# Two-layer trunk of differential attention, gated spatial mixing and convolutional feed-forward

A Trainium2 kernel in Tile, and a series of changes to it. Each change is traced through the code, then its result is given.

Each of two layers normalises the residual `hT`, projects it to queries, keys, values and gates, runs causal differential attention and a spatial gating unit, and adds their output projection; a gated feed-forward part with short convolutions follows, and a last norm ends the kernel. Matrix operands are split into a high and a low F32R part, and their partial products accumulate in one-bank PSUM tiles of the tags `mm`, `sc` and `tr`. The attention loop works on twelve units (four heads, three blocks of query rows) as a software pipeline, while the generator `products()` is advanced a few steps per iteration with `run(steps, n)`. Reads of finished banks are queued in `due`, one entry per step. Semaphores follow from the tiles' reads and writes, and inside the pinned region `pin` also chains the calls that go through it, engine by engine, in the order of the code.

## The inputs

The reference program's inputs, by name, type and shape:

~~~text
x: float32 [1, 512, 1024]
positions: int32 [1, 512]
attn_norm: float32 [2, 1024]
w_in: float32 [2, 1024, 2560]
sgu_v_norm: float32 [2, 512]
sgu_w_spatial: float32 [2, 4, 128, 128]
sgu_b_spatial: float32 [2, 4, 128]
lambda_q1: float32 [2, 64]
lambda_k1: float32 [2, 64]
lambda_q2: float32 [2, 64]
lambda_k2: float32 [2, 64]
subln_gain: float32 [2, 128]
w_out: float32 [2, 1024, 1024]
ffn_norm: float32 [2, 1024]
w_up: float32 [2, 1024, 5632]
conv_w: float32 [2, 3, 5632]
conv_b: float32 [2, 5632]
w_down: float32 [2, 2816, 1024]
final_norm: float32 [1024]
~~~

## The kernel

This version passes the check below. Parts that the changes do not touch are left out, as marked.

~~~python
import math
from collections import deque
from contextlib import ExitStack
from functools import partial
import numpy as np
import concourse.bass as bass
import concourse.tile as tile
from concourse import mybir
from concourse._compat import with_exitstack
from concourse.masks import make_identity
F32 = mybir.dt.float32
F32R = mybir.dt.float32r
BF16 = mybir.dt.bfloat16
I32 = mybir.dt.int32
AF = mybir.ActivationFunctionType
ALU = mybir.AluOpType
PSUM = bass.MemoryType.PSUM
P = 128
S = 512
D = 1024
KD = D // P
NT = S // P
DEPTH = 2
D_SGU = 512
NG = 4
NH = 4
HD = 64
ROT = 16
HALF = ROT // 2
D_FF = 2816
NF = D_FF // P
EPS = 1e-6
THETA = 500000.0
FF_SPLIT = (12, 10)
BLOCKS = ((0, 1), (2,), (3,))
HEAD_LATE = 5
MIX_AT = (4, 7, 9, 10)
NEG = -1e30
C_AN = 0
C_FN = C_AN + DEPTH * KD
C_LN = C_FN + DEPTH * KD
C_CW = C_LN + KD
C_CB = C_CW + DEPTH * 2 * NF * 3
C_SL = C_CB + DEPTH * 2 * NF
C_VN = C_SL + DEPTH
N_PAR = C_VN + DEPTH * NG
def _pieces():
    out, rest = [], 2.0 * math.pi
    for _ in range(4):
        e = math.floor(math.log2(rest))
        q = 2.0 ** (e - 11)
        c = math.floor(rest / q) * q
        out.append(c)
        rest -= c
    return out
TWO_PI = _pieces()
MAGIC = 1.5 * 2.0**23
@with_exitstack
def trunk(ctx: ExitStack, tc, a, out):
    nc = tc.nc
    pool = lambda name, bufs, **kw: ctx.enter_context(tc.tile_pool(name=name, bufs=bufs, **kw))
# ... lines 62 to 71 left out
    def slot(name):
        return sp.tile([P, S], F32R, tag="s", name=name)
    def fslot(name):
        return sp.tile([P, S], F32, tag="s", name=name)
    def tmp(name, n=S):
        return tp.tile([P, 514], F32, tag="t", name=name)[:, :n]
    def mm_bank(name):
        return ps_mm.tile([P, S], F32, tag="mm", name=name)
    def sc_bank(name):
        return ps_sc.tile([P, S], F32, tag="sc", name=name)
    def tr_bank(name):
        return ps_tr.tile([P, S], F32, tag="tr", name=name)
# ... lines 84 to 86 left out
    def pin(i):
        if pinned[0]:
            i = i.ins
            if i.engine in last:
                tc.add_manual_dep(i, last[i.engine], order, reason="order")
            last[i.engine] = i.name
    class Ordered:
        def __init__(self, engine):
            self.engine = engine
        def __getattr__(self, op):
            return lambda *args, **kw: pin(getattr(self.engine, op)(*args, **kw))
# ... lines 98 to 100 left out
    hT = [cp.tile([P, S], F32, tag=f"hT{m}", name=f"hT{m}") for m in range(KD)]
    par = cp.tile([P, N_PAR], F32, name="par")
    nc.scalar.dma_start(out=par[:, :C_CW], in_=a["par"][:, :C_CW])
    warm = cp.tile([P, 1], F32, name="warm")
    dve.memset(warm, 0.0)
    act.activation(warm, warm, AF.Sin)
    zeros = cp.tile([P, S], BF16, name="zeros")
# ... lines 108 to 125 left out
    AHEAD = [2]
    def block(i):
        while len(loaded) <= min(i + AHEAD[0], len(specs) - 1):
            j = len(loaded)
            wide = isinstance(specs[j], list)
            n = 1024 if wide else specs[j].shape[-1]
            if j >= len(specs) - 6:
                loaded.append(kept(j, n))
                continue
            raw = wp.tile([P, 1024], F32, tag="raw", name=f"raw{j}")[:, :n]
            h = wp.tile([P, 1024], F32R, tag="wh", name=f"wh{j}")[:, :n]
            lo = wp.tile([P, 1024], F32R, tag="wl", name=f"wl{j}")[:, :n]
            queue = sync if j < 6 else nc.sync
            if wide:
                for at, half in enumerate(specs[j]):
                    o = raw.rearrange("p (k i c) -> p i k c", k=2, i=2)[:, at]
                    queue.dma_start(out=o, in_=half.rearrange("p (k c) -> p k c", k=2))
            else:
                queue.dma_start(out=raw, in_=specs[j])
            i_l = j % (len(specs) // DEPTH)
            if 10 <= i_l < 20:
                act.activation(lo, raw, AF.Identity, scale=-1.0)
                nc.gpsimd.dma_start(out=lo, in_=raw.bitcast(F32R), accum_op=ALU.add)
                act.copy(h, raw)
                loaded.append((h, lo))
                continue
            act.copy(h, raw)
            eng = gps if (j > 6 and i_l != 27 if i_l < 28 else j % 3 == 1) else dve
            for c in range(0, n, S) if eng is gps else (0,):
                c = slice(c, min(n, c + S) if eng is gps else n)
                eng.tensor_sub(lo[:, c], raw[:, c], h.bitcast(F32)[:, c])
            loaded.append((h, lo))
        return loaded[i]
    def opening():
        first = []
        for m in range(KD):
            sync.dma_start(out=hT[m], in_=a["xT"][m])
            r, h, lo = fslot(f"or{m}"), slot(f"oh{m}"), slot(f"ol{m}")
            for i, half in enumerate(specs[m // 2]):
                sync.dma_start(out=r[:, i * 256 : i * 256 + 256], in_=half[:, m % 2 * 256 : m % 2 * 256 + 256])
            first.append((h, lo))
            def halved(c):
                dve.tensor_copy(h[:, c], r[:, c])
                dve.tensor_sub(lo[:, c], r[:, c], h.bitcast(F32)[:, c])
            if m == 0:
                halved(slice(0, 256))
            norm.scaled(m)
            if m == 0:
                halved(slice(256, S))
            if m > 0:
                act.copy(h, r)
                dve.tensor_sub(lo, r, h.bitcast(F32))
            norm.squared(m)
            if m > 0:
                for _ in range(2):
                    next(rotary)
            if m == 5:
                loaded.extend([None] * 4)
                AHEAD[0] = 0
                block(4)
# ... lines 186 to 189 left out
    def kept(j, n):
        raw = wp.tile([P, 1024], F32, tag="raw", name=f"raw{j}")[:, :n]
# ... lines 192 to 201 left out
    def next_block():
        nxt[0] += 1
        return block(nxt[0] - 1)
    def feat_step(banks, x, w, col, first, last):
        (xh, xl), (h, lo) = x, w
        for j, b in enumerate(banks):
            c = slice(col + j * P, col + j * P + P)
            mm(b, h[:, c], xh, start=first, stop=False)
            mm(b, h[:, c], xl, start=False, stop=False)
            mm(b, lo[:, c], xh, start=False, stop=last)
    def feat_gemm(banks, xs):
        for k, x in enumerate(xs):
            if k % 4 == 0:
                w = next_block()
            feat_step(banks, x, w, k % 4 * 256, k == 0, k == len(xs) - 1)
            yield
    def tok_step(outs, x, w, first, last):
        (xh, xl), (h, lo) = x, w
        for t, o, opens, closes in outs:
            ts = slice(t * P, (t + 1) * P)
            mm(o, xh[:, ts], h, start=first and opens, stop=False)
            mm(o, xh[:, ts], lo, start=False, stop=False)
            mm(o, xl[:, ts], h, start=False, stop=last and closes)
    def tok_gemm(banks, xs):
        outs = [(t, banks[t // 2][:, t % 2 * 256 : t % 2 * 256 + 256], t % 2 == 0, t % 2 == 1) for t in range(NT)]
        for k, x in enumerate(xs):
            if k % 4 == 0:
                h, lo = next_block()
            c = slice(k % 4 * 256, (k % 4 + 1) * 256)
            tok_step(outs, x, (h[:, c], lo[:, c]), k == 0, k == len(xs) - 1)
            yield
    def tok_wide(banks, xs, ws=None):
        for k, x in enumerate(xs):
            if ws:
                w = ws[k]
            else:
                if k % 2 == 0:
                    h, lo = next_block()
                c = slice(k % 2 * S, k % 2 * S + S)
                w = h[:, c], lo[:, c]
            if ws and k == 0:
                for c in (slice(0, 256), slice(256, S)):
                    outs = [(t, b[:, c], c.start == 0, False) for t, b in enumerate(banks)]
                    tok_step(outs, x, [p[:, c] for p in w], True, False)
                    yield
                continue
            for t in (0, 2):
                tok_step([(t + i, banks[t + i], True, True) for i in range(2)], x, w, k == 0, k == len(xs) - 1)
                yield
    def run(steps, n=None):
        for i, _ in enumerate(steps):
            if due:
                due.popleft()()
            if i + 1 == n:
                break
    due = deque()
    def nothing():
        pass
    def flush():
        while due:
            due.popleft()()
    ident = cp.tile([P, P], F32, name="ident")
    make_identity(nc, ident)
    mask = cp.tile([P, S], F32, name="mask")
    gps.memset(mask, 0.0)
# ... lines 267 to 270 left out
    CT = cp.tile([P, S], F32, name="CT")
    ST = cp.tile([P, S], F32, name="ST")
    wides = []
    def rotary_tables():
        W = NT * HALF
        posf = sm.tile([P, NT], F32, tag="posf", name="posf", bufs=1)
# ... lines 277 to 279 left out
        T = lambda n: sm.tile([P, W], F32, tag=n, name=n, bufs=1)
# ... lines 281 to 288 left out
        def turns(name, unit):
            k = T(name)
            v.tensor_scalar(k, r, 1.0 / (2.0 * math.pi) / unit, MAGIC, op0=ALU.mult, op1=ALU.add)
            yield
            v.tensor_scalar(k, k, MAGIC, unit, op0=ALU.subtract, op1=ALU.mult)
            yield
            return k
        def less(k, c):
            v.scalar_tensor_tensor(r, k, -TWO_PI[c], r, op0=ALU.mult, op1=ALU.add)
            yield
# ... lines 299 to 324 left out
        for nm, src, dst, fill in (("c", cs, CT, 1.0), ("s", sn, ST, 0.0)):
            wide = tp.tile([P, 514], F32, tag="t", name=f"wide{nm}")[:, :S]
# ... lines 327 to 345 left out
    SHUF = [(i + HALF if i < HALF else i - HALF if i < ROT else i) for i in range(32)]
    def rsqrt(x, n, name):
        y = sm.tile([P, n], F32, tag=f"rs{n}", name=name, bufs=4)
        t = sm.tile([P, n], F32, tag=f"rt{n}", name=f"{name}t", bufs=2)
        v = nc.vector
        v.tensor_scalar(y.bitcast(I32), x.bitcast(I32), -0.5, 1597463007.0, op0=ALU.mult, op1=ALU.add)
        v.tensor_scalar(x, x, -0.5, None, op0=ALU.mult)
        for _ in range(3):
            v.tensor_mul(t, x, y)
            v.tensor_mul(t, t, y)
            v.scalar_tensor_tensor(y, t, 1.5, y, op0=ALU.add, op1=ALU.mult)
        return y
    class Norm:
        def __init__(self, tag, gcol):
            self.tag, self.gcol = tag, gcol
            self.acc = lp.tile([P, S], F32, tag="acc", name=f"acc_{tag}", bufs=1)
            self.parts = []
        def feed(self, m):
            self.scaled(m)
            self.squared(m)
        def scaled(self, m):
            g = par[:, self.gcol + m : self.gcol + m + 1]
            h = slot(f"gh{m}_{self.tag}")
            lo = slot(f"gl{m}_{self.tag}")
            act.activation(h, hT[m], AF.Identity, scale=g)
            dve.scalar_tensor_tensor(lo, hT[m], g, h.bitcast(F32), op0=ALU.mult, op1=ALU.subtract)
            self.parts.append((h, lo))
        def squared(self, m):
            sq = self.acc if m == 0 else tmp(f"sq{m}_{self.tag}")
            act.activation(sq, hT[m], AF.Square)
            if m > 0:
                (dve if m == KD - 1 or self.tag == "a0" else gps).tensor_add(self.acc, self.acc, sq)
        def sums(self):
            bank = tr_bank(f"ss_{self.tag}")
            for t in range(NT):
                transpose(bank[:, t * P : (t + 1) * P], self.acc[:, t * P : (t + 1) * P], ident)
            ss = sm.tile([P, NT], F32, tag="ss", name=f"ss_{self.tag}", bufs=2)
            dve.reduce_sum(ss, bank.rearrange("p (t d) -> p t d", t=NT), axis=mybir.AxisListType.X)
            nc.vector.tensor_scalar(ss, ss, 1.0 / D, EPS, op0=ALU.mult, op1=ALU.add)
            self.rcol = rsqrt(ss, NT, f"rcol_{self.tag}")
        def rows(self):
            rb = tr_bank(f"sr_{self.tag}")
            for t in range(NT):
                transpose(
                    rb[:, t * P : (t + 1) * P], self.rcol[:, t : t + 1].to_broadcast([P, P]), ident
                )
            self.rstd = lp.tile([P, S], F32, tag="rstd", name=f"rstd_{self.tag}")
            nc.scalar.copy(self.rstd, rb)
    def split(name, src, eng=None):
        h, lo = slot(f"{name}h"), slot(f"{name}l")
        act.copy(h, src)
        (eng or dve).tensor_sub(lo, src, h.bitcast(F32))
        return h, lo
    posi = sm.tile([P, NT], I32, tag="posi", name="posi", bufs=1)
    nc.scalar.dma_start(out=posi, in_=a["pos"])
    invf = sm.tile([P, HALF], F32, tag="invf", name="invf", bufs=1)
# ... lines 402 to 407 left out
    for l in range(DEPTH):
# ... lines 409 to 412 left out
        bsb = lp.tile([P, NG, P], F32, tag="bsb", name=f"bsb{l}")
        sync.dma_start(out=bsb, in_=a["b_s"][l].partition_broadcast(P))
        wsp = tmp(f"wsp{l}").rearrange("p (g q) -> p g q", g=NG)
        sync.dma_start(out=wsp, in_=a["w_sT"][l])
        def small():
            lpr = sm.tile([P, 2, HD], F32, tag="lpr", name=f"lpr{l}", bufs=1)
            dve.tensor_mul(lpr, lamv[:, 0::2, :], lamv[:, 1::2, :])
            lsum = sm.tile([P, 2], F32, tag="lsum", name=f"lsum{l}", bufs=1)
            dve.reduce_sum(lsum, lpr, axis=mybir.AxisListType.X)
            act.activation(lsum, lsum, AF.Exp)
            nlam = sm.tile([P, 1], F32, tag="nlam", name=f"nlam{l}", bufs=2)
            dve.tensor_sub(nlam, lsum[:, 1:2], lsum[:, 0:1])
            dve.tensor_scalar(nlam, nlam, -lam_init, None, op0=ALU.add)
            sgain = sm.tile([P, 1], F32, tag="sgain", name=f"sgain{l}", bufs=2)
            dve.tensor_scalar(sgain, par[:, C_SL + l : C_SL + l + 1], 1.0 - lam_init, None, op0=ALU.mult)
            return nlam, sgain
        ws = lp.tile([P, NG, 2, P], F32R, tag="ws", name=f"ws{l}")
        def spatial():
            gps.affine_select(
                out=wsp, in_=wsp, compare_op=ALU.is_ge, fill=0.0, base=0,
                pattern=[[0, NG], [1, P]], channel_multiplier=-1,
            )
            act.copy(ws[:, :, 0], wsp)
            gps.tensor_sub(ws[:, :, 1], wsp, ws.bitcast(F32)[:, :, 0])
        qs, ks = [None] * NH, [None] * NH
        va = [lp.tile([P, NH, 2, P], F32R, tag=f"va{t}", name=f"va{t}_{l}") for t in range(NT)]
        scale = HD**-0.5
        def rope(banks, store, at, name):
            t1, sh = [None, None], [None, None]
            def turn(j):
                sh[j] = tmp(f"{name}{l}_{at + j}sh")
                dve.stream_shuffle(sh[j], banks[j], SHUF)
                t1[j] = tmp(f"{name}{l}_{at + j}t1")
                dve.tensor_mul(t1[j], banks[j], Cr)
                eng = dve if name == "k" and at + j == 0 else gps
                eng.tensor_mul(sh[j], sh[j], Sr)
                eng.tensor_add(t1[j], t1[j], sh[j])
            def part(j):
                store[at + j] = split(f"{name}{l}_{at + j}", t1[j])
            return [partial(turn, 0), partial(turn, 1), partial(part, 0), partial(part, 1)]
        later = deque()
        def query_banks(hp):
            return [mm_bank(f"q{2 * hp + j}_{l}") for j in range(2)]
        def queries(hp):
            banks = query_banks(hp)
            yield from feat_gemm(banks, xs)
            turned = rope(banks, qs, 2 * hp, "q")
            due.extend(turned[:2] + [nothing] * 2 + turned[2:])
# ... lines 461 to 469 left out
        def values(hp):
            banks = [mm_bank(f"va{b}_{hp}_{l}") for b in range(2)]
            yield from tok_gemm(banks, xs)
            def view(t):
                src = banks[t // 2][:, t % 2 * 256 : t % 2 * 256 + 256].rearrange("p (h d) -> p h d", h=2)
                return src, va[t][:, 2 * hp : 2 * hp + 2], norm.rcol[:, t : t + 1]
            def high(t):
                src, dst, r = view(t)
                act.activation(dst[:, :, 0], src, AF.Identity, scale=r)
            def low(t):
                src, dst, r = view(t)
                dve.scalar_tensor_tensor(
                    dst[:, :, 1], src, r, dst.bitcast(F32)[:, :, 0], op0=ALU.mult, op1=ALU.subtract
                )
            due.extend([
                lambda: (high(0), high(1)), lambda: (low(0), low(1), high(2), high(3)), lambda: (low(2), low(3)),
            ])
        vg, us, ya, ys = [None] * NT, [None] * NG, [None] * NH, [None] * NG
        def gate_work(banks):
            gs = sm.tile([P, NT * NG], F32, tag="gs", name=f"gs{l}", bufs=1)
            vts, sqs = [None] * NT, [None] * NT
            r = []
            def gelu(t):
                vts[t] = fslot(f"vs{l}_{t}")
                act.activation(vts[t], banks[t], AF.Gelu_apprx_tanh, scale=norm.rcol[:, t : t + 1])
            def sums(t):
                sqs[t] = tmp(f"vq{l}_{t}")
                act.activation(sqs[t], vts[t], AF.Square)
                dve.reduce_sum(
                    gs[:, NG * t : NG * t + NG], sqs[t].rearrange("p (g d) -> p g d", d=P), axis=mybir.AxisListType.X
                )
            def root():
                nc.vector.tensor_scalar(gs, gs, 1.0 / P, EPS, op0=ALU.mult, op1=ALU.add)
                r.append(rsqrt(gs, NT * NG, f"gr{l}"))
            def normed(t):
                v3 = vts[t].rearrange("p (g d) -> p g d", d=P)
                rb = r[0][:, NG * t : NG * t + NG].unsqueeze(2).to_broadcast([P, NG, P])
                dve.tensor_tensor(out=v3, in0=v3, in1=rb, op=ALU.mult)
            def part(t):
                vg[t] = split(f"vg{l}_{t}", vts[t])
            return gelu, sums, root, normed, part
        def gates(c):
            banks = [mm_bank(f"u{2 * c + j}_{l}") for j in range(2)]
            yield from feat_gemm(banks, xs)
            def one(j):
                us[2 * c + j] = fslot(f"u{2 * c + j}_{l}")
                dve.tensor_mul(us[2 * c + j], banks[j], norm.rstd)
            due.extend([partial(one, 0), partial(one, 1)])
        def gelu(g):
            act.activation(us[g], us[g], AF.Gelu_apprx_tanh)
        def mix(g):
            bm = [mm_bank(f"mx{l}_{g}_{j}") for j in range(2)]
            vsl = slice(g * P, g * P + P)
            for t in range(NT):
                b = bm[t // 2][:, t % 2 * 2 * P : t % 2 * 2 * P + 2 * P]
                vh, vl = vg[t]
                mm(b, vh[:, vsl], ws[:, g].rearrange("p x q -> p (x q)"), start=True, stop=False)
                mm(b[:, :P], vl[:, vsl], ws[:, g, 0], start=False, stop=True)
            def biased():
                ys[g] = fslot(f"y{l}_{g}")
                gain = par[:, C_VN + l * NG + g : C_VN + l * NG + g + 1]
                for j in range(2):
                    y = ys[g].rearrange("p (c q) -> p c q", c=NT)[:, 2 * j : 2 * j + 2]
                    parts = bm[j].rearrange("p (c x q) -> p c x q", c=2, x=2)
                    bias = bsb[:, g, :].unsqueeze(1).to_broadcast([P, 2, P])
                    dve.scalar_tensor_tensor(y, parts[:, :, 0], gain, bias, op0=ALU.mult, op1=ALU.add)
                    dve.scalar_tensor_tensor(y, parts[:, :, 1], gain, y, op0=ALU.mult, op1=ALU.add)
            return biased
        def gated(g):
            dve.tensor_mul(ys[g], ys[g], us[g])
            ys[g] = split(f"ys{l}_{g}", ys[g])
        class Head:
            def __init__(self, h):
                self.o = tmp(f"o{l}_{h}")
                self.esum = sm.tile([P, 2, NT], F32, tag="esum", name=f"esum{l}_{h}")
                self.ssq = sm.tile([P, NT], F32, tag="ssq", name=f"ssq{l}_{h}")
        class Unit:
            def __init__(self, h, qts, head):
                self.h, self.qts, self.head = h, qts, head
                ends = np.cumsum([(qt + 1) * P for qt in qts])
                self.n = int(ends[-1])
                self.blocks = [(qt, int(e) - (qt + 1) * P, (qt + 1) * P) for qt, e in zip(qts, ends)]
                self.closes = qts[-1] == NT - 1
                self.name = f"{l}_{h}_{qts[0]}"
            def scores(self):
                (qh, ql), (kh, kl) = qs[self.h], ks[self.h]
                bk = [sc_bank(f"sc{self.name}_{c}") for c in range(2)]
                for x, y, st, en in ((qh, kh, True, False), (qh, kl, False, False), (ql, kh, False, True)):
                    for qt, o, n in self.blocks:
                        for c in range(2):
                            rows = slice(c * HD, (c + 1) * HD)
                            mm(
                                bk[c][:, o : o + n], x[rows, n - P : n], y[rows, :n],
                                start=st and o == 0, stop=en and qt == self.qts[-1],
                            )
                self.mn = sm.tile([P, 2, len(self.qts)], F32, tag=f"mn{len(self.qts)}", name=f"mn{self.name}")
                self.p = [tmp(f"s{self.name}_{c}") for c in range(2)]
                for c in range(2):
                    for j, (qt, o, n) in reversed(list(enumerate(self.blocks))):
                        dve.tensor_tensor_reduce(
                            out=self.p[c][:, o : o + n], in0=bk[c][:, o : o + n], in1=mask[:, S - n :],
                            op0=ALU.add, op1=ALU.min, scale=-scale, scalar=3e38, accum_out=self.mn[:, c, j : j + 1],
                        )
            def exps(self):
                for c in range(2):
                    for j, (qt, o, n) in reversed(list(enumerate(self.blocks))):
                        p = self.p[c][:, o : o + n]
                        act.activation(
                            p, p, AF.Exp, bias=self.mn[:, c, j : j + 1], scale=-1.0,
                            accum_out=self.head.esum[:, c, qt : qt + 1],
                        )
            def difference(self):
                k = len(self.qts)
                e0, e1 = [self.head.esum[:, c, self.qts[0] : self.qts[0] + k] for c in range(2)]
                cf = sm.tile([P, 2, k], F32, tag=f"cf{k}", name=f"cf{self.name}")
                nc.vector.reciprocal(cf[:, 0], e1)
                nc.vector.scalar_tensor_tensor(cf[:, 1], e0, nlam, cf[:, 0], op0=ALU.mult, op1=ALU.mult)
                for j, (qt, o, n) in enumerate(self.blocks):
                    p0, p1 = [self.p[c][:, o : o + n] for c in range(2)]
                    dve.scalar_tensor_tensor(p0, p1, cf[:, 1, j : j + 1], p0, op0=ALU.mult, op1=ALU.add)
            def turn(self):
                self.bt = tr_bank(f"at{self.name}")
                for o in range(0, self.n, P):
                    transpose(self.bt[:, o : o + P], self.p[0][:, o : o + P], ident)
            def high(self):
                n = self.n
                self.a = [ap_.tile([P, S], F32R, tag=f"aT{x}", name=f"aT{x}{self.name}") for x in "hl"]
                act.copy(self.a[0][:, :n], self.bt[:, :n])
            def low(self):
                n = self.n
                ah, al = self.a
                dve.tensor_sub(al[:, :n], self.bt[:, :n], ah.bitcast(F32)[:, :n])
            def values(self):
                ah, al = self.a
                self.bo = tr_bank(f"av{self.name}")
                for j, (qt, o, n) in enumerate(self.blocks):
                    left = 2 * j * P
                    for kt in range(qt + 1):
                        ksl = slice(o + kt * P, o + kt * P + P)
                        v = va[kt][:, self.h]
                        b = self.bo[:, left : left + 2 * P]
                        mm(b, ah[:, ksl], v.rearrange("p x d -> p (x d)"), start=kt == 0, stop=False)
                        mm(b[:, :P], al[:, ksl], v[:, 0], start=False, stop=kt == qt)
            def out(self):
                k, q0 = len(self.qts), self.qts[0]
                dve.reduce_sum(
                    self.head.o[:, q0 * P : (q0 + k) * P].rearrange("p (t d) -> p t d", d=P),
                    self.bo[:, : 2 * k * P].rearrange("p (t x d) -> p t d x", x=2, d=P),
                    axis=mybir.AxisListType.X,
                )
            def out_square(self):
                for qt in self.qts:
                    sq = sm.tile([P, P], F32, tag="osq", name=f"osq{l}_{self.h}_{qt}", bufs=2)
                    act.activation(
                        sq, self.head.o[:, qt * P : qt * P + P], AF.Square, accum_out=self.head.ssq[:, qt : qt + 1]
                    )
            def out_rms(self):
                v, ssq = nc.vector, self.head.ssq
                r0 = sm.tile([P, NT], F32, tag="r0", name=f"r0{self.name}")
                v.reciprocal(r0, self.head.esum[:, 0])
                v.tensor_mul(ssq, ssq, r0)
                v.tensor_mul(ssq, ssq, r0)
                v.tensor_scalar(ssq, ssq, 1.0 / P, EPS, op0=ALU.mult, op1=ALU.add)
                self.r = rsqrt(ssq, NT, f"or{self.name}")
                v.tensor_mul(self.r, self.r, r0)
            def out_norm(self):
                o3 = self.head.o.rearrange("p (t d) -> p t d", t=NT)
                dve.tensor_tensor(out=o3, in0=o3, in1=self.r.unsqueeze(2).to_broadcast([P, NT, P]), op=ALU.mult)
            def out_turn(self):
                self.bt = (mm_bank, mm_bank, sc_bank, tr_bank)[self.h](f"ot{self.name}")
                for t in range(NT):
                    transpose(self.bt[:, t * P : (t + 1) * P], self.head.o[:, t * P : (t + 1) * P], ident)
            def out_high(self):
                yh, yl = ya[self.h] = slot(f"yah{self.name}"), slot(f"yal{self.name}")
                act.activation(yh, self.bt, AF.Identity, scale=sgain)
            def out_low(self):
                yh, yl = ya[self.h]
                dve.scalar_tensor_tensor(yl, self.bt, sgain, yh.bitcast(F32), op0=ALU.mult, op1=ALU.subtract)
        def products():
            banks = [sc_bank(f"vs{t}_{l}") for t in range(2)] + [mm_bank(f"vs{t}_{l}") for t in (2, 3)]
            yield from tok_wide(banks, xs, first if l == 0 else None)
            gelu, sums, root, normed, part = gate_work(banks)
            def of(f, *n):
                return lambda: [f(i) for i in n]
            due.extend(([nothing] * 4 if l == 0 else []) + [of(gelu, 2, 3), of(gelu, 0, 1)])
            q = query_banks(0)
            yield from feat_gemm(q, xs)
            turn0, turn1, part0, part1 = rope(q, qs, 0, "q")
            due.extend([turn0, turn1, of(sums, 0, 1), of(sums, 2, 3), part0, part1, root])
            due.extend(of(f, t) for f in (normed, part) for t in range(2))
            later.extend(of(f, t) for f in (normed, part) for t in (2, 3))
            yield from keys(0)
            yield from values(0)
            yield from queries(1)
            yield from keys(1)
            yield from values(1)
            yield from gates(0)
            yield from gates(1)
            yield from project()
        pairs, final = [], []
        def project():
            pairs.extend([mm_bank(f"wo{2 * c + j}_{l}") for j in range(2)] for c in range(2))
            for k0 in range(0, KD - 2, 2):
                w = next_block()
                for c in range(2):
                    for k in (k0, k0 + 1):
                        x = [ya[0], ya[1], ya[2], ys[0], ys[1], ys[2]][k]
                        feat_step(pairs[c], x, w, (2 * c + k - k0) * 256, k == 0, False)
                        yield
            final.append(next_block())
        def project_last(k):
            for c in range(2):
                feat_step(pairs[c], mixed[k], final[0], (2 * c + k - KD + 2) * 256, False, k == KD - 1)
        pinned[0] = True
        last.clear()
        steps = products()
        if l == 0:
            run(steps, 16)
            norm.sums()
            for _ in rotary:
                pass
# ... lines 691 to 694 left out
        else:
# ... lines 696 to 703 left out
            dve.tensor_mul(Cr, CT, norm.rstd)
            dve.tensor_mul(Sr, ST, norm.rstd)
        run(steps, 28 - (22 if l == 0 else 15))
        spatial()
        run(steps, 12)
        flush()
        nlam, sgain = small()
        todo = [(h, qts) for h in range(NH) for qts in BLOCKS]
        units = []
        biased = []
        def at(i):
            return units[i] if 0 <= i < len(units) else None
        for i in range(len(todo) + 2):
            u0 = None
            u1, u2, u3 = at(i - 1), at(i - 2), at(i - 3)
            ot, n3 = [u if u and u.closes else None for u in (at(i - HEAD_LATE), at(i - HEAD_LATE + 1))]
            if u3:
                u3.out()
            if biased:
                biased.pop()()
            if i < len(todo):
                h, qts = todo[i]
                if qts[0] == 0:
                    head = Head(h)
                units.append(Unit(h, qts, head))
                u0 = units[i]
                u0.scores()
            run(steps, 1)
            if ot:
                ot.out_turn()
                ot.out_high()
            if u1:
                u1.turn()
            if u0:
                u0.exps()
            if ot:
                ot.out_low()
            if i == len(todo):
                gelu(0)
                gelu(1)
            if u3:
                u3.out_square()
                if u3.closes:
                    u3.out_rms()
            run(steps, 1)
            if u1:
                u1.high()
            if u0:
                u0.difference()
            if u1:
                u1.low()
            if n3:
                n3.out_norm()
            if u2:
                u2.values()
            if i in MIX_AT:
                biased.append(mix(MIX_AT.index(i)))
            for _ in range(2 if i == 1 else 1):
                if later:
                    later.popleft()()
            if i < 10:
                run(steps, 2 if i < 6 else 1)
            if i == len(todo):
                gated(0)
                gelu(2)
                gelu(3)
        end = units[-1]
        end.out()
        run(steps, 1)
        gated(1)
        end.out_square()
        end.out_rms()
        run(steps, 2)
        gated(2)
        run(steps, 2)
        end.out_norm()
        gated(3)
        run(steps)
        mixed = [ya[0], ya[1], ya[2], ys[0], ys[1], ys[2], ys[3], None]
        late = [sc_bank(f"wo{4 + j}_{l}") for j in range(2)]
        more = feat_gemm(late, mixed)
        AHEAD[0] = 1
# ... lines 786 to 794 left out
        flush()
        norm = Norm(f"f{l}", C_FN + l * KD)
        def residual(m0, banks):
            for m, b in enumerate(banks, m0):
                dve.tensor_add(hT[m], b, hT[m])
                if m > m0:
                    norm.feed(m - 1)
            norm.feed(m)
        AHEAD[0] = 0
        block(nxt[0] + 1)
        residual(0, pairs[0] + pairs[1])
        run(more)
        block(nxt[0] + 2)
        AHEAD[0] = 2
        residual(4, late)
        banks = [mm_bank(f"wo{6 + j}_{l}") for j in range(2)]
        run(feat_gemm(banks, mixed))
        residual(6, banks)
        pinned[0] = False
        xs = norm.parts
        def conv(bank, f, name):
            u = tmp(f"up_{name}", S + 2)
            gps.memset(u[:, 0:2], 0.0)
            dve.tensor_mul(u[:, 2:], bank, norm.rstd)
            w = lambda j: par[:, C_CW + (l * 2 * NF + f) * 3 + j :][:, 0:1]
            b = par[:, C_CB + l * 2 * NF + f :][:, 0:1]
            c = tmp(name)
            act.activation(c, u[:, 0:S], AF.Identity, scale=w(0), bias=b)
            for j in (1, 2):
                dve.scalar_tensor_tensor(c, u[:, j : j + S], w(j), c, op0=ALU.mult, op1=ALU.add)
            return c
        f0 = 0
        last_layer = l == DEPTH - 1
        for half in range(2):
            nf = FF_SPLIT[half]
            acts = []
            for pr in range(nf // 2):
                f = f0 + 2 * pr
                gb = [mm_bank(f"g{f + j}_{l}") for j in range(2)]
                steps = feat_gemm(gb, xs)
                vb = [mm_bank(f"v{f + j}_{l}") for j in range(2)]
                more = feat_gemm(vb, xs)
                if half == 0 and pr == 0:
                    run(steps)
                    norm.sums()
                    run(more, 3)
                    norm.rows()
                run(steps)
                gs = []
                for j in range(2):
                    c = conv(gb[j], f + j, f"cg{l}_{f + j}")
                    act.activation(c, c, AF.Silu)
                    gs.append(c)
                run(more)
                for j in range(2):
                    c = conv(vb[j], NF + f + j, f"cv{l}_{f + j}")
                    dve.tensor_mul(c, c, gs[j])
                    acts.append(split(f"ac{l}_{f + j}", c, gps))
            f0 += nf
            if half == 1 and not last_layer:
                norm = Norm(f"a{l + 1}", C_AN + (l + 1) * KD)
            for c in range(2 if half == 1 and last_layer else 4):
                banks = [mm_bank(f"dn{half}_{2 * c + j}_{l}") for j in range(2)]
# ... lines 858 to 865 left out
    H = S // 2
    gain = [par[:, C_LN + m : C_LN + m + 1] for m in range(KD)]
    acc = lp.tile([P, S], F32, tag="acc", name="acc_last")
    last_sq = []
    def squares(m, cs, n):
        x = hT[m][:, cs]
        sq = acc if m == 0 else tmp(f"sq{m}_{cs.start}", n)
        if n < S and m == KD - 1:
            dve.tensor_mul(sq, x, x)
        else:
            act.activation(sq, x, AF.Square)
        if m == KD - 1 and cs.start > 0:
            last_sq.append(sq)
        elif m > 0:
            (dve if m > 5 else gps).tensor_add(acc[:, cs], acc[:, cs], sq)
        act.activation(x, x, AF.Identity, scale=gain[m])
    for m in range(4):
        squares(m, slice(0, S), S)
    def products(th, c, js, amid=None):
        cs = slice(th * H, th * H + H)
        bank = mm_bank(f"dl{th}_{c}_{js[0]}")
        outs = {j: bank[:, i * H : (i + 1) * H] for i, j in enumerate(js)}
        for k, (xh, xl) in enumerate(acts):
            if amid and k in amid:
                amid[k]()
            xh, xl = xh[:, cs], xl[:, cs]
            last_k = k == len(acts) - 1
            for j in js:
                h, lo = [w[:, j * P : (j + 1) * P] for w in weights[c][k]]
                mm(outs[j], h, xh, start=k == 0 and j == js[0], stop=False)
                mm(outs[j], h, xl, start=False, stop=False)
                mm(outs[j], lo, xh, start=False, stop=last_k and j == js[-1])
        for j in js:
            m = 2 * c + j
            dve.tensor_add(hT[m][:, cs], outs[j], hT[m][:, cs])
            squares(m, cs, H)
    def sums(name, src):
        bank = tr_bank(name)
        for t in range(2):
            transpose(bank[:, t * P : (t + 1) * P], src[:, t * P : (t + 1) * P], ident)
        ss = sm.tile([P, 2], F32, tag="ss2", name=name, bufs=3)
        dve.reduce_sum(ss, bank[:, :H].rearrange("p (t d) -> p t d", t=2), axis=mybir.AxisListType.X)
        return ss
    def most(th):
        ss = sums(f"ss_last{th}", acc[:, th * H : th * H + H])
        dve.tensor_scalar(ss, ss, 1.0 / D, EPS, op0=ALU.mult, op1=ALU.add)
        return ss
    def columns(th, ss):
        t = sm.tile([P, 2], F32, tag="st2", name=f"st_last{th}", bufs=2)
        r = sm.tile([P, 2], F32, tag="sr2", name=f"rcol_last{th}", bufs=2)
        if th == 1:
            s7 = sums("ss_end", last_sq[0])
            dve.scalar_tensor_tensor(ss, s7, 1.0 / D, ss, op0=ALU.mult, op1=ALU.add)
        act.activation(r, ss, AF.Sqrt)
        xm = sm.tile([P, 2], F32, tag="sm2", name=f"sm_last{th}", bufs=2)
        dve.tensor_scalar(xm, ss, -0.5, None, op0=ALU.mult)
        dve.reciprocal(r, r)
        dve.tensor_mul(t, xm, r)
        dve.tensor_mul(t, t, r)
        dve.scalar_tensor_tensor(r, t, 1.5, r, op0=ALU.add, op1=ALU.mult)
        return r
    def result(th, r):
        cs = slice(th * H, th * H + H)
        bank, other = tr_bank(f"sr_last{th}"), mm_bank(f"sc_last{th}")
        for b in (bank, other):
            for t in range(2):
                transpose(b[:, t * P : (t + 1) * P], r[:, t : t + 1].to_broadcast([P, P]), ident)
        rstd = lp.tile([P, H], F32, tag="rstd", name=f"rstd_last{th}")
        act.copy(rstd, other[:, :H])
        for m in range(0, KD, 2):
            y = fslot(f"y{th}_{m}")
            for j in range(2):
                yj, x = y[:, j * H : (j + 1) * H], hT[m + j][:, cs]
                if (m + j) in (4, 6):
                    gps.tensor_mul(yj, x, rstd)
                else:
                    dve.tensor_mul(yj, x, bank[:, :H])
            (nc.sync if m % 4 == 0 else nc.scalar).dma_start(out=out[m : m + 2, :, cs].rearrange("m p s -> p m s"), in_=y.rearrange("p (m s) -> p m s", m=2))
    pinned[0] = True
    last.clear()
    act.activation(warm, hT[3][:, 0:1], AF.Square)
    act.activation(warm, warm, AF.Sqrt)
    weights = {}
    for c in (2, 3):
        weights[c] = [w for k in range(0, len(acts), 4) for w in next_block()]
        products(0, c, (0, 1))
    products(1, 2, (0, 1))
    r = []
    products(1, 3, (0,), {2: lambda: r.append(columns(0, most(0)))})
    products(1, 3, (1,), {2: lambda: result(0, r[0]), 7: lambda: r.append(most(1))})
    result(1, columns(1, r[1]))
def _block(w, c0, n, k0, nk):
    b = w[k0 * P : (k0 + nk) * P, c0 : c0 + n].reshape(nk, P, n)
    return b.transpose(1, 0, 2).reshape(P, nk * n)
def _feat(w, c0):
    return [_block(w, c0, 256, k, 4) for k in range(0, KD, 4)]
def _cols(v):
    return v.reshape(v.shape[0] // P, P, *v.shape[1:]).swapaxes(0, 1)
def _layout(i):
# ... lines 965 to 968 left out
    for l in range(DEPTH):
        w = w_in[l]
        win.append([b for c in (o_v, o_q, o_v + 256, o_k, o_a, o_q + 256, o_k + 256, o_a + 256, 0, 256) for b in _feat(w, c)])
        wo = w_out[l].reshape(KD, P, D)[[4, 5, 6, 0, 1, 2, 3, 7]].reshape(D, D)
        part = lambda c, k, n: _block(wo, 256 * c, 256, k, n)
# ... lines 974 to 1001 left out
def kernel(**inputs):
# ... lines 1003 to 1006 left out
    for name, v in _layout({k: np.asarray(v) for k, v in inputs.items()}).items():
        v = np.ascontiguousarray(v)
        arrays[f"in_{name}"] = v
        aps[name] = nc.dram_tensor(f"in_{name}", v.shape, mybir.dt.from_np(v.dtype), kind="ExternalInput").ap()
    out = nc.dram_tensor("out_0", (KD, P, S), F32, kind="ExternalOutput").ap()
# ... lines 1012 to 1017 left out
~~~

## The check

Each version is built for the chip and then run in the instruction-level simulator with its race detector on. The run must end, and the outputs must be finite and agree with the reference within bounds. A version can fail by a data race (a PSUM bank conflict among them), a semaphore race, a deadlock, NaN or inf, wrong values, a read of memory that it has not written, or a refusal by the build. The simulator fills memory that was never written with NaN and refuses most reads of bytes that still belong to an earlier tile. Tile gives a tile its slot at its first write; tiles of one tag take their slots in the order in which the code first writes them, while other ready work may be reordered; a deadlock over slots is found when the kernel is built.

## Change 1, to the kernel above

~~~diff
--- before.py
+++ after.py
@@ -34,7 +34,7 @@
 FF_SPLIT = (12, 10)
 BLOCKS = ((0, 1), (2,), (3,))
 HEAD_LATE = 5
-MIX_AT = (4, 7, 9, 10)
+MIX_AT = (5, 7, 9, 10)
 NEG = -1e30
 C_AN = 0
 C_FN = C_AN + DEPTH * KD
~~~

The change moves the first entry of `MIX_AT` from 4 to 5, so `mix(0)` is issued one iteration later in the attention loop. Two things are to be checked: whether the two `mm` banks of `mix(0)` can get slots at iteration 5 beside the banks that `products()` then holds, and whether `biased()` has written `ys[0]` before `gated(0)` reads it.

`pairs` keeps four `mm` tiles live together, so the tag has at least four slots. The stages between `tok_wide` and `project()` take eight steps each, and the loop starts at step 41 with four steps per iteration up to iteration 5. `mix(0)` now follows step 62, when `values(1)`, steps 57 to 64, holds two banks; its own two make four. At the head of iteration 6 `biased.pop()()` reads both on `dve`, before `gates(0)` first writes its two at step 65. The `due` entries at steps 65 to 67 read `values(1)`'s banks, so iteration 7 has two slots beside `gates(0)` for the `out_turn()` bank and, once `out_low()` has read that, for `mix(1)`.

`mix(0)` reads `vg`, whose last `later` entry is popped in iteration 3. Its `biased()` writes `ys[0]` in iteration 6, while `gated(0)` is called when `i == len(todo)`, iteration 12. Both go through `dve`, which `pin` chains in code order, and both touch the same tile, so the write precedes the read.

Verdict: it passes the check.

Result: the version passed the check.

## Change 2, on top of change 1

~~~diff
--- before.py
+++ after.py
@@ -426,14 +426,15 @@
             sgain = sm.tile([P, 1], F32, tag="sgain", name=f"sgain{l}", bufs=2)
             dve.tensor_scalar(sgain, par[:, C_SL + l : C_SL + l + 1], 1.0 - lam_init, None, op0=ALU.mult)
             return nlam, sgain
-        ws = lp.tile([P, NG, 2, P], F32R, tag="ws", name=f"ws{l}")
+        ws_h = lp.tile([P, NG, P], F32R, tag="wsh", name=f"wsh{l}")
+        ws_l = lp.tile([P, NG, P], F32R, tag="wsl", name=f"wsl{l}")
         def spatial():
             gps.affine_select(
                 out=wsp, in_=wsp, compare_op=ALU.is_ge, fill=0.0, base=0,
                 pattern=[[0, NG], [1, P]], channel_multiplier=-1,
             )
-            act.copy(ws[:, :, 0], wsp)
-            gps.tensor_sub(ws[:, :, 1], wsp, ws.bitcast(F32)[:, :, 0])
+            act.copy(ws_h, wsp)
+            gps.tensor_sub(ws_l, wsp, ws_h.bitcast(F32))
         qs, ks = [None] * NH, [None] * NH
         va = [lp.tile([P, NH, 2, P], F32R, tag=f"va{t}", name=f"va{t}_{l}") for t in range(NT)]
         scale = HD**-0.5
@@ -518,22 +519,23 @@
         def gelu(g):
             act.activation(us[g], us[g], AF.Gelu_apprx_tanh)
         def mix(g):
-            bm = [mm_bank(f"mx{l}_{g}_{j}") for j in range(2)]
-            vsl = slice(g * P, g * P + P)
+            bm = mm_bank(f"mx{l}_{g}")
             for t in range(NT):
-                b = bm[t // 2][:, t % 2 * 2 * P : t % 2 * 2 * P + 2 * P]
+                osl = bm[:, t * P : (t + 1) * P]
                 vh, vl = vg[t]
-                mm(b, vh[:, vsl], ws[:, g].rearrange("p x q -> p (x q)"), start=True, stop=False)
-                mm(b[:, :P], vl[:, vsl], ws[:, g, 0], start=False, stop=True)
+                vsl = slice(g * P, g * P + P)
+                mm(osl, vh[:, vsl], ws_h[:, g, :], start=True, stop=False)
+                mm(osl, vh[:, vsl], ws_l[:, g, :], start=False, stop=False)
+                mm(osl, vl[:, vsl], ws_h[:, g, :], start=False, stop=True)
             def biased():
                 ys[g] = fslot(f"y{l}_{g}")
-                gain = par[:, C_VN + l * NG + g : C_VN + l * NG + g + 1]
-                for j in range(2):
-                    y = ys[g].rearrange("p (c q) -> p c q", c=NT)[:, 2 * j : 2 * j + 2]
-                    parts = bm[j].rearrange("p (c x q) -> p c x q", c=2, x=2)
-                    bias = bsb[:, g, :].unsqueeze(1).to_broadcast([P, 2, P])
-                    dve.scalar_tensor_tensor(y, parts[:, :, 0], gain, bias, op0=ALU.mult, op1=ALU.add)
-                    dve.scalar_tensor_tensor(y, parts[:, :, 1], gain, y, op0=ALU.mult, op1=ALU.add)
+                dve.scalar_tensor_tensor(
+                    ys[g].rearrange("p (c q) -> p c q", c=NT),
+                    bm.rearrange("p (c q) -> p c q", c=NT),
+                    par[:, C_VN + l * NG + g : C_VN + l * NG + g + 1],
+                    bsb[:, g, :].unsqueeze(1).to_broadcast([P, NT, P]),
+                    op0=ALU.mult, op1=ALU.add,
+                )
             return biased
         def gated(g):
             dve.tensor_mul(ys[g], ys[g], us[g])
@@ -717,6 +719,11 @@
             u0 = None
             u1, u2, u3 = at(i - 1), at(i - 2), at(i - 3)
             ot, n3 = [u if u and u.closes else None for u in (at(i - HEAD_LATE), at(i - HEAD_LATE + 1))]
+            if ot:
+                ot.out_turn()
+                ot.out_high()
+            if n3:
+                n3.out_norm()
             if u3:
                 u3.out()
             if biased:
@@ -728,17 +735,14 @@
                 units.append(Unit(h, qts, head))
                 u0 = units[i]
                 u0.scores()
+            if ot:
+                ot.out_low()
             run(steps, 1)
-            if ot:
-                ot.out_turn()
-                ot.out_high()
             if u1:
                 u1.turn()
             if u0:
                 u0.exps()
-            if ot:
-                ot.out_low()
-            if i == len(todo):
+            elif i == len(todo):
                 gelu(0)
                 gelu(1)
             if u3:
@@ -752,15 +756,12 @@
                 u0.difference()
             if u1:
                 u1.low()
-            if n3:
-                n3.out_norm()
             if u2:
                 u2.values()
             if i in MIX_AT:
                 biased.append(mix(MIX_AT.index(i)))
-            for _ in range(2 if i == 1 else 1):
-                if later:
-                    later.popleft()()
+            if later:
+                later.popleft()()
             if i < 10:
                 run(steps, 2 if i < 6 else 1)
             if i == len(todo):
~~~

The change splits `ws` into `ws_h` and `ws_l`, accumulates each `mix` in one bank, and moves the head-output calls and `later` pops. Two things are to be checked: whether each `osl` group in `bm` is complete before the next group's `start=True` clears bits across the bank, and whether `out_turn()`'s earlier `mm` bank can be released by `out_low()` before later `mm` tiles need the slot.

Every `osl` of `bm` is 128 columns of one bank, 128 partitions tall, and takes three matmuls: `vh` by `ws_h` with `start=True`, `vh` by `ws_l`, `vl` by `ws_h` with `stop=True`. The loop over `t` issues all three before the next group. The Trainium skill, page "PSUM — Partial Sum Buffer", says that the flag clears written-bits across the bank, not data, and that PSUM writes land in issue order. Group `t` is therefore whole when group `t` + 1 clears the bits, nothing adds to it again, and `biased()` reads four complete sums.

In iterations 7 and 10 `out_turn()` takes one `mm` bank, with `out_high()` next and `out_low()` after `scores()`. Between them `scores()` takes `sc` banks only, so the `dve` reductions ahead of `out_low()` need no `mm` slot. `pairs` shows at least four slots. In iteration 7 `gates(0)` holds two; in iteration 10 `gates(1)` holds two and `mix(2)` one until `biased.pop()()`. With `ot` that is four, and `mix(1)` and `mix(3)` come after `out_low()`.

Verdict: it passes the check.

Result: the version passed the check.

## Change 3, to the kernel above

~~~diff
--- before.py
+++ after.py
@@ -34,7 +34,7 @@
 FF_SPLIT = (12, 10)
 BLOCKS = ((0, 1), (2,), (3,))
 HEAD_LATE = 5
-MIX_AT = (4, 7, 9, 10)
+MIX_AT = (4, 5, 8, 11)
 NEG = -1e30
 C_AN = 0
 C_FN = C_AN + DEPTH * KD
@@ -169,7 +169,7 @@
                 dve.tensor_sub(lo[:, c], r[:, c], h.bitcast(F32)[:, c])
             if m == 0:
                 halved(slice(0, 256))
-            norm.scaled(m)
+            norm.scaled(m, 256 if m == 0 else S)
             if m == 0:
                 halved(slice(256, S))
             if m > 0:
@@ -215,13 +215,18 @@
                 w = next_block()
             feat_step(banks, x, w, k % 4 * 256, k == 0, k == len(xs) - 1)
             yield
-    def tok_step(outs, x, w, first, last):
+    def tok_step(outs, x, w, first, last, late=None):
         (xh, xl), (h, lo) = x, w
-        for t, o, opens, closes in outs:
-            ts = slice(t * P, (t + 1) * P)
-            mm(o, xh[:, ts], h, start=first and opens, stop=False)
-            mm(o, xh[:, ts], lo, start=False, stop=False)
-            mm(o, xl[:, ts], h, start=False, stop=last and closes)
+        parts = [(xh, h), (xh, lo), (xl, h)]
+        rounds = [parts] if late is None else [[p for i, p in enumerate(parts) if i != late], [parts[late]]]
+        for i, some in enumerate(rounds):
+            for t, o, opens, closes in outs:
+                for j, (xp, wp_) in enumerate(some):
+                    opening_, closing = i == j == 0, some is rounds[-1] and j == len(some) - 1
+                    mm(
+                        o, xp[:, t * P : (t + 1) * P], wp_,
+                        start=first and opens and opening_, stop=last and closes and closing,
+                    )
     def tok_gemm(banks, xs):
         outs = [(t, banks[t // 2][:, t % 2 * 256 : t % 2 * 256 + 256], t % 2 == 0, t % 2 == 1) for t in range(NT)]
         for k, x in enumerate(xs):
@@ -242,11 +247,13 @@
             if ws and k == 0:
                 for c in (slice(0, 256), slice(256, S)):
                     outs = [(t, b[:, c], c.start == 0, False) for t, b in enumerate(banks)]
-                    tok_step(outs, x, [p[:, c] for p in w], True, False)
+                    for t in (0, 2):
+                        tok_step(outs[t : t + 2], x, [p[:, c] for p in w], True, False, 2)
                     yield
                 continue
             for t in (0, 2):
-                tok_step([(t + i, banks[t + i], True, True) for i in range(2)], x, w, k == 0, k == len(xs) - 1)
+                outs = [(t + i, banks[t + i], True, True) for i in range(2)]
+                tok_step(outs, x, w, k == 0, k == len(xs) - 1, 1 if ws and k in (1, 2) else None)
                 yield
     def run(steps, n=None):
         for i, _ in enumerate(steps):
@@ -363,12 +370,14 @@
         def feed(self, m):
             self.scaled(m)
             self.squared(m)
-        def scaled(self, m):
+        def scaled(self, m, n=S):
             g = par[:, self.gcol + m : self.gcol + m + 1]
             h = slot(f"gh{m}_{self.tag}")
             lo = slot(f"gl{m}_{self.tag}")
-            act.activation(h, hT[m], AF.Identity, scale=g)
-            dve.scalar_tensor_tensor(lo, hT[m], g, h.bitcast(F32), op0=ALU.mult, op1=ALU.subtract)
+            for c in [slice(o, o + n) for o in range(0, S, n)]:
+                x = hT[m][:, c]
+                act.activation(h[:, c], x, AF.Identity, scale=g)
+                dve.scalar_tensor_tensor(lo[:, c], x, g, h.bitcast(F32)[:, c], op0=ALU.mult, op1=ALU.subtract)
             self.parts.append((h, lo))
         def squared(self, m):
             sq = self.acc if m == 0 else tmp(f"sq{m}_{self.tag}")
@@ -636,7 +645,7 @@
                 o3 = self.head.o.rearrange("p (t d) -> p t d", t=NT)
                 dve.tensor_tensor(out=o3, in0=o3, in1=self.r.unsqueeze(2).to_broadcast([P, NT, P]), op=ALU.mult)
             def out_turn(self):
-                self.bt = (mm_bank, mm_bank, sc_bank, tr_bank)[self.h](f"ot{self.name}")
+                self.bt = (tr_bank if self.h == NH - 1 else sc_bank)(f"ot{self.name}")
                 for t in range(NT):
                     transpose(self.bt[:, t * P : (t + 1) * P], self.head.o[:, t * P : (t + 1) * P], ident)
             def out_high(self):
@@ -672,7 +681,7 @@
             for k0 in range(0, KD - 2, 2):
                 w = next_block()
                 for c in range(2):
-                    for k in (k0, k0 + 1):
+                    for k in (k0 + 1, k0) if k0 == 2 else (k0, k0 + 1):
                         x = [ya[0], ya[1], ya[2], ys[0], ys[1], ys[2]][k]
                         feat_step(pairs[c], x, w, (2 * c + k - k0) * 256, k == 0, False)
                         yield
@@ -761,10 +770,11 @@
             for _ in range(2 if i == 1 else 1):
                 if later:
                     later.popleft()()
-            if i < 10:
-                run(steps, 2 if i < 6 else 1)
+            if i not in (5, 6, 8):
+                run(steps, 2 if i < 5 else 1)
             if i == len(todo):
                 gated(0)
+            if i > len(todo):
                 gelu(2)
                 gelu(3)
         end = units[-1]
@@ -807,7 +817,7 @@
         block(nxt[0] + 2)
         AHEAD[0] = 2
         residual(4, late)
-        banks = [mm_bank(f"wo{6 + j}_{l}") for j in range(2)]
+        banks = [tr_bank(f"wo{6 + j}_{l}") for j in range(2)]
         run(feat_gemm(banks, mixed))
         residual(6, banks)
         pinned[0] = False
~~~

The change respaces `MIX_AT` and the loop's steps, postpones products in `tok_step`, chunks `scaled`, reorders four `project` steps, delays two `gelu` calls and moves some outputs to `sc` and `tr` banks. Two things are to be checked: whether `us[2]` and `us[3]` are written before their `gelu` and `gated` calls, and whether the moved `mix` banks are released before `gates` and `project` need `mm` slots.

From iteration 5 the loop runs 2, 2, 3, 2, then 3 steps each, so iteration 12 ends with step 81 and iteration 13 covers 82 to 84. `gates(1)` is steps 73 to 80; its `due` entries write `us[2]` at step 81 and `us[3]` at 82. `if i > len(todo):` is met only in iteration 13, after step 84, so both exist for `gelu(2)` and `gelu(3)`; their `gated` calls follow the loop.

`pairs` shows at least four `mm` slots, and `out_turn()` takes none now; heads 0 to 2 use an `sc` bank, taken after `scores()` and its reductions and read by `out_low()` before the next `scores()`. Each `mix` holds two until the next iteration's `biased.pop()()`. `mix(0)` and `mix(1)`, iterations 4 and 5, stand beside `values(1)` and are freed before `gates(0)` opens at step 65, iteration 7. Steps 65 to 67 free `values(1)`; `mix(2)`, iteration 8, is freed before `gates(1)` opens at step 73, iteration 10. Steps 73 and 74 free `gates(0)`; `mix(3)`, iteration 11, is freed before step 81 opens `pairs[0]`. Steps 81 and 82 free `gates(1)`, and step 83 opens `pairs[1]`.

Verdict: it passes the check.

Result: the version passed the check.

## Change 4, on top of change 3

~~~diff
--- before.py
+++ after.py
@@ -681,7 +681,7 @@
             for k0 in range(0, KD - 2, 2):
                 w = next_block()
                 for c in range(2):
-                    for k in (k0 + 1, k0) if k0 == 2 else (k0, k0 + 1):
+                    for k in (k0, k0 + 1):
                         x = [ya[0], ya[1], ya[2], ys[0], ys[1], ys[2]][k]
                         feat_step(pairs[c], x, w, (2 * c + k - k0) * 256, k == 0, False)
                         yield
@@ -726,6 +726,11 @@
             u0 = None
             u1, u2, u3 = at(i - 1), at(i - 2), at(i - 3)
             ot, n3 = [u if u and u.closes else None for u in (at(i - HEAD_LATE), at(i - HEAD_LATE + 1))]
+            if ot:
+                ot.out_turn()
+                ot.out_high()
+            if n3:
+                n3.out_norm()
             if u3:
                 u3.out()
             if biased:
@@ -737,10 +742,9 @@
                 units.append(Unit(h, qts, head))
                 u0 = units[i]
                 u0.scores()
+            if ot:
+                ot.out_low()
             run(steps, 1)
-            if ot:
-                ot.out_turn()
-                ot.out_high()
             if u1:
                 u1.turn()
             if u0:
@@ -847,7 +851,7 @@
                 if half == 0 and pr == 0:
                     run(steps)
                     norm.sums()
-                    run(more, 3)
+                    run(more, 4)
                     norm.rows()
                 run(steps)
                 gs = []
@@ -909,25 +913,19 @@
             m = 2 * c + j
             dve.tensor_add(hT[m][:, cs], outs[j], hT[m][:, cs])
             squares(m, cs, H)
-    def sums(name, src):
-        bank = tr_bank(name)
+    ones = cp.tile([P, 1], F32, name="ones")
+    nc.vector.memset(ones, 1.0)
+    sums = {}
+    def squared(th, src, start, stop):
+        if start:
+            sums[th] = tr_bank(f"ss_last{th}")
         for t in range(2):
-            transpose(bank[:, t * P : (t + 1) * P], src[:, t * P : (t + 1) * P], ident)
-        ss = sm.tile([P, 2], F32, tag="ss2", name=name, bufs=3)
-        dve.reduce_sum(ss, bank[:, :H].rearrange("p (t d) -> p t d", t=2), axis=mybir.AxisListType.X)
-        return ss
-    def most(th):
-        ss = sums(f"ss_last{th}", acc[:, th * H : th * H + H])
-        dve.tensor_scalar(ss, ss, 1.0 / D, EPS, op0=ALU.mult, op1=ALU.add)
-        return ss
-    def columns(th, ss):
-        t = sm.tile([P, 2], F32, tag="st2", name=f"st_last{th}", bufs=2)
-        r = sm.tile([P, 2], F32, tag="sr2", name=f"rcol_last{th}", bufs=2)
-        if th == 1:
-            s7 = sums("ss_end", last_sq[0])
-            dve.scalar_tensor_tensor(ss, s7, 1.0 / D, ss, op0=ALU.mult, op1=ALU.add)
+            mm(sums[th][:, t : t + 1], src[:, t * P : (t + 1) * P], ones, start=start and t == 0, stop=stop and t == 1)
+    def columns(th, src, start):
+        squared(th, src, start, True)
+        ss, r, xm, t = [sm.tile([P, 2], F32, tag=f"{n}2", name=f"{n}_last{th}", bufs=2) for n in ("ss", "sr", "sm", "st")]
+        dve.tensor_scalar(ss, sums[th][:, :2], 1.0 / D, EPS, op0=ALU.mult, op1=ALU.add)
         act.activation(r, ss, AF.Sqrt)
-        xm = sm.tile([P, 2], F32, tag="sm2", name=f"sm_last{th}", bufs=2)
         dve.tensor_scalar(xm, ss, -0.5, None, op0=ALU.mult)
         dve.reciprocal(r, r)
         dve.tensor_mul(t, xm, r)
@@ -961,9 +959,10 @@
         products(0, c, (0, 1))
     products(1, 2, (0, 1))
     r = []
-    products(1, 3, (0,), {2: lambda: r.append(columns(0, most(0)))})
-    products(1, 3, (1,), {2: lambda: result(0, r[0]), 7: lambda: r.append(most(1))})
-    result(1, columns(1, r[1]))
+    half = [acc[:, th * H : th * H + H] for th in range(2)]
+    products(1, 3, (0,), {2: lambda: r.append(columns(0, half[0], True))})
+    products(1, 3, (1,), {2: lambda: result(0, r[0]), 7: lambda: squared(1, half[1], True, False)})
+    result(1, columns(1, last_sq[0], False))
 def _block(w, c0, n, k0, nk):
     b = w[k0 * P : (k0 + nk) * P, c0 : c0 + n].reshape(nk, P, n)
     return b.transpose(1, 0, 2).reshape(P, nk * n)
~~~

The change moves `out_turn()` and `out_high()` ahead of `scores()`, adds an early `out_norm()` and a second `out_low()` to the calls that stay, restores `project`'s order, delays `norm.rows()` a step, and sums the last norm's squares by matmul with `ones`. Two things are to be checked: whether `out_turn()`'s `sc` bank can be released, in its readers' pinned order, when `scores()` needs two, and whether both columns of `sums[1]` keep their partial sums until `columns` finishes them.

Four `mm` banks for `pairs` and the two `tr` banks of `residual(6, banks)`, which `feat_gemm` fills together, leave two of PSUM's eight for `sc`. In iteration 7 the closing unit 2 is `ot`, and its `out_turn()` now takes one before `scores()` is called. Unit 7's first `mm` puts `bk[0]` in the other; the second, into `bk[1]`, finds none.

The `out_turn()` bank has two readers: `out_high()` on `act`, and `out_low()` on `dve`, called twice, both times after `scores()`. `pin` holds `out_low()` behind the reduction of `bk[1]`, which waits for the blocked `mm`. `bk[0]` is no way out: two of its three products follow that `mm` in the tensor engine's order, and its reduction needs them. Both slots stay held.

`squared(1, half[1], True, False)` sets `start` at `t` = 0 only. By the Trainium skill, page "PSUM — Partial Sum Buffer", that clears the bank's bits, so column 1 first overwrites; the second call has no `start` and adds to both. That place is right, but the circle comes before it.

Verdict: it deadlocks.

Result: the version deadlocked.

~~~text
DeadlockException: Deadlock detected!
Tile bsb1_4920 (needed by I-4921, InstDMACopy from kernel.py::97) is waiting for a slot of tag 'bsb' of pool 'lp' (bufs=1); all of that tag's slots are held by bsb0_283.
Tile sc0_2_2_1_1453 (needed by I-1455, InstMatmult from kernel.py::97) is waiting for a slot of tag 'sc' of pool 'ps_sc' (bufs=2); all of that tag's slots are held by ot0_0_3_1443, sc0_2_2_0_1452.
Tile raw22_1908 (needed by I-1911, InstDMACopy from kernel.py::144) is waiting for a slot of tag 'raw' of pool 'wp' (bufs=3); all of that tag's slots are held by raw19_1574, raw20_1716, raw21_1818.
If the tiles on a line above must be live at the same time, raise bufs= for their tag or give some of them another tag.
  line 1021, in kernel: with tile.TileContext(nc) as tc:
~~~
